# A change to a kernel

A Trainium2 kernel in Tile. Each change is traced through the code before it is run; then its result is given, and at the end why.

## The inputs

From the reference program:

~~~python
D_MODEL = 1024
BATCH = 1
SEQ = 512
DEPTH = 2
N_EVEN = (DEPTH + 1) // 2
N_ODD = DEPTH // 2
NORM_EPS = 1e-6
RG_WIDTH = D_MODEL
RG_HEADS = 8
RG_HEAD_DIM = RG_WIDTH // RG_HEADS
RG_CONV = 4
RG_C = 8.0
RG_CONV_LEFT = 2
SC_WIDTH = D_MODEL
SC_CONV = 3
SC_CONV_LEFT = 1
EVEN_IN = 2 * RG_WIDTH + 4 * SC_WIDTH
EVEN_MIX = RG_WIDTH + SC_WIDTH
GLA_HEADS = 4
GLA_KEY = D_MODEL // 2
GLA_VAL = D_MODEL
GLA_DK = GLA_KEY // GLA_HEADS
GLA_DV = GLA_VAL // GLA_HEADS
GLA_RANK = 16
GLA_NORMALIZER = 16.0
GLA_CHUNK = 64
ODD_IN = 2 * GLA_KEY + 2 * GLA_VAL + 2 * GLA_RANK
N_A_LAYERS = DEPTH // 2
N_B_LAYERS = DEPTH - N_A_LAYERS
HEAD_DIM = 64
SB_HEADS = D_MODEL // HEAD_DIM
NSA_HEADS = D_MODEL // HEAD_DIM
NSA_KV_HEADS = 4
NSA_GROUP = NSA_HEADS // NSA_KV_HEADS
N_BRANCHES = 3
ROPE_DIMS = HEAD_DIM // 4
ROPE_THETA = 500000.0
D_FF = -(-8 * D_MODEL // (3 * 256)) * 256
Q_BLOCK = 128
SEL_Q_BLOCK = 64
CMP_BLOCK = 32
CMP_STRIDE = 16
CMP_HIDDEN = 4 * HEAD_DIM
SEL_BLOCK = 64
def setup_inputs(seed=0):
    out = dict(first_inputs(seed))
    for name, value in second_inputs(seed + 1).items():
        if name != "x":
            out[name + "_2"] = value
    return out
def setup_inputs(seed=0):
    import zlib
    import numpy as np
    out = dict(_drawn_inputs(seed))
    spreads = {}
    factors = {'rg_gate_b': 8.0,
     'ffn1_norm_2': 8.0,
     'mix_norm_2': 6.218,
     'ffn2_norm_2': 8.0,
     'kv_norm_2': 8.0,
     'nsa_k_norm_2': 8.0,
     'cmp_pos_k_2': 8.0,
     'cmp_pos_v_2': 36.208,
     'nsa_q_norm_2': 8.0}
    for name, (base, spread) in spreads.items():
        noise = np.random.default_rng([zlib.crc32(name.encode()), seed]).standard_normal(out[name].shape)
        drawn = base * np.exp(spread * noise) if base else spread * noise
        out[name] = __import__('jax').numpy.asarray(drawn.astype(out[name].dtype))
    for name, factor in factors.items():
        out[name] = (out[name] * factor).astype(out[name].dtype)
    return out
~~~

## The kernel

This version passes the check below. Parts that the changes do not touch are left out, as marked.

~~~python
from contextlib import ExitStack
import numpy as np
import concourse.bass as bass
import concourse.tile as tile
from concourse import mybir
F32 = mybir.dt.float32
F32R = mybir.dt.float32r
AF = mybir.ActivationFunctionType
OP = mybir.AluOpType
AX = mybir.AxisListType
PSUM = bass.MemoryType.PSUM
T = 512
WS = 2
FULL = slice(None)
HALVES = [slice(0, 256), slice(256, 512)]
EPS = 1e-6
NEG = -1e30
_COLS = [
    ("even_pre", 8), ("even_post", 8), ("odd_pre", 8), ("odd_post", 8),
    ("ffn1_0", 8), ("ffn1_1", 8), ("mix_0", 8), ("mix_1", 8), ("ffn2_0", 8), ("ffn2_1", 8), ("kv", 8),
    ("conv_w", 32), ("conv_b", 8), ("sc_w", 24), ("gate_b", 32), ("lam", 16), ("b_gate", 8),
    ("pos_k", 16), ("pos_v", 16),
]
COL = {}
# ... lines 25 to 28 left out
NCOL = _n
_CC = [("ident", 128), ("one", 2), ("eps", 2), ("half", 2)]
_CG = [("low", 128), ("upp", 128), ("reset", 512)]
_CS = [("tri", 128), ("neg", 128), ("past", 128)]
_CN = [("causal", 512), ("cos", 32), ("sin", 32), ("ccos", 8), ("csin", 8), ("cmask", 128), ("anyv", 4), ("bmask", 4)]
def _offsets(cols):
    o, n = {}, 0
    for k, w in cols:
        o[k] = (n, w)
        n += w
    return o, n
class Table:
    def __init__(self, t, cols):
        self.t, (self.o, self.n) = t, _offsets(cols)
    def __getitem__(self, k):
        n, w = self.o[k]
        return self.t[:, n:n + w]
class Kernel:
    def __init__(self, tc, A, start=None, stop=None):
        self.tc, self.nc, self.A, self.start, self.stop = tc, tc.nc, A, start, stop
    def tmp(self, w=512, dt=F32, name="tmp"):
        return self.tp.tile([128, w], dt, tag="tmp" if dt == F32 else "tmpr", name=name)
    def wload(self, src, n=2048):
        nc = self.nc
        ws = self.sb.tile([128, n], F32, tag="ws", name="ws")
        wh = self.sb.tile([128, n], F32R, tag="wh", name="wh")
        wl = self.sb.tile([128, n], F32R, tag="wl", name="wl")
        with self.tc.high_priority():
            nc.sync.dma_start(ws, src)
            for a in range(0, n, 1024):
                b = min(a + 1024, n)
                nc.scalar.activation(wh[:, a:b], ws[:, a:b], AF.Copy)
                nc.vector.tensor_tensor(wl[:, a:b], ws[:, a:b], wh[:, a:b].bitcast(F32), OP.subtract)
        return wh, wl
    def mm3(self, ps, L, R, start, stop):
        mm = self.nc.tensor.matmul
        mm(ps, L[0], R[0], start=start, stop=False)
        mm(ps, L[0], R[1], start=False, stop=False)
        mm(ps, L[1], R[0], start=False, stop=stop)
    def hilo(self, src, hi, lo):
        self.nc.scalar.activation(hi, src, AF.Copy)
        self.nc.vector.tensor_tensor(lo, src, hi.bitcast(F32), OP.subtract)
    def proj(self, w, x, width=256, nk=8, ms=None):
        wh, wl = w
        ms = range(width // 128) if ms is None else ms
        out = [self.pj.tile([128, T], F32, tag="pj", name="pj") for _ in ms]
        for ps, m in zip(out, ms):
            for k in range(nk):
                s = slice(k * width + m * 128, k * width + m * 128 + 128)
                self.mm3(ps, (wh[:, s], wl[:, s]), (x[0][:, k, :], x[1][:, k, :]), k == 0, k == nk - 1)
        return out
    def proj_t(self, w, x, tt):
        wh, wl = w
        ps = self.pj.tile([128, 256], F32, tag="pj", name="pjt")
        s = slice(tt * 128, tt * 128 + 128)
        for k in range(8):
            c = slice(k * 256, k * 256 + 256)
            self.mm3(ps, (x[0][:, k, s], x[1][:, k, s]), (wh[:, c], wl[:, c]), k == 0, k == 7)
        return ps
    def sq_acc(self, N, src, m, s=FULL):
        nc = self.nc
        if m == 0:
            if s.start in (None, 0):
                N["acc"] = self.sb.tile([128, T], F32, tag="acc", name="acc")
            nc.scalar.activation(N["acc"][:, s], src, AF.Square)
        else:
            q = self.sb.tile([128, T], F32, tag="sq", name="sq")
            nc.scalar.activation(q[:, s], src, AF.Square)
            nc.gpsimd.tensor_tensor(N["acc"][:, s], N["acc"][:, s], q[:, s], OP.add)
    def rstd(self, N, s=FULL):
        nc = self.nc
        if s.start in (None, 0):
            N["R"] = self.sb.tile([128, T], F32, tag="R", name="R")
# ... lines 102 to 104 left out
        ps = self.pss.tile([128, T], F32, tag="ss", name="ss")[:, s]
        nc.tensor.matmul(ps, self.ones, ah, start=True, stop=False)
        nc.tensor.matmul(ps, self.ones, al, start=False, stop=True)
# ... lines 108 to 111 left out
    def newton(self, ms, y, t, table=True):
        nc = self.nc
        if table:
            nc.scalar.activation(y, ms, AF.Abs_reciprocal_sqrt)
        else:
            nc.scalar.activation(y, ms, AF.Ln)
            nc.scalar.activation(y, y, AF.Exp, scale=-0.5)
        nc.vector.tensor_tensor(t, ms, y, OP.mult)
        nc.vector.tensor_tensor(t, t, y, OP.mult)
        nc.vector.tensor_scalar(t, t, -0.5, 1.5, op0=OP.mult, op1=OP.add)
    def r_tok(self, R):
        nc = self.nc
        ps = self.pss.tile([128, 4, 128], F32, tag="ss", name="rt")
        for j in range(4):
            nc.tensor.transpose(ps[:, j, :], R[:, 128 * j:128 * j + 128], self.ident)
        r = self.sb.tile([128, 4], F32, tag="rtok", name="rtok")
        nc.vector.tensor_copy(r, ps[:, :, 0])
        return r
    def xg_new(self):
        return (self.sb.tile([128, 8, T], F32R, tag="xh", name="xh"),
                self.sb.tile([128, 8, T], F32R, tag="xl", name="xl"))
    def xg(self, xg, m, g, s=FULL):
        nc = self.nc
        gc = self.prm[:, COL[g] + m:COL[g] + m + 1]
        nc.scalar.activation(xg[0][:, m, s], self.h[m][:, s], AF.Copy, scale=gc)
        nc.vector.scalar_tensor_tensor(xg[1][:, m, s], self.h[m][:, s], gc, xg[0][:, m, s].bitcast(F32),
                                       op0=OP.mult, op1=OP.subtract)
    def finish(self, m, g, s=FULL):
        if g is None:
            self.nc.sync.dma_start(self.A["out"][:, m, s], self.h[m][:, s])
            return
        if m == 0 and s.start in (None, 0):
            self.xn, self.N = self.xg_new(), {}
        self.xg(self.xn, m, g, s)
        self.sq_acc(self.N, self.h[m][:, s], m, s)
    def post(self, N, x, tag, g, nxt, s):
        nc = self.nc
        for m in range(8):
            gc = self.prm[:, COL[g] + m:COL[g] + m + 1]
            t = self.tp.tile([128, 256], F32, tag=tag, name="xs")
            nc.sync.dma_start(t, x[:, m, s])
            h = self.h[m][:, s]
            nc.vector.scalar_tensor_tensor(h, h, gc, N["R"][:, s], op0=OP.mult, op1=OP.mult)
            nc.gpsimd.tensor_tensor(h, t, h, OP.add)
            self.finish(m, nxt, s)
    def out_post(self, chunks, Y, x, tag, g, nxt):
        nc = self.nc
        W, N = [self.wload(c) for c in chunks], {}
        A, B = HALVES
        def out(m, s):
            wh, wl = W[m // 4]
            ps = self.pj.tile([128, T], F32, tag="pj", name="y")
            for k in range(4):
                c = slice(k * 512 + m % 4 * 128, k * 512 + m % 4 * 128 + 128)
                self.mm3(ps[:, s], (wh[:, c], wl[:, c]), [t[:, s] for t in Y[k]], k == 0, k == 3)
            nc.vector.tensor_tensor(self.h[m][:, s], ps[:, s], self.h[m][:, s], OP.add)
            self.sq_acc(N, self.h[m][:, s], m, s)
# ... lines 169 to 179 left out
    def out_part(self, m, w, Y, first):
        wh, wl = w
        ps = self.pj.tile([128, T], F32, tag="pj", name="y")
        for k in range(4):
            c = slice(k * 512 + m % 4 * 128, k * 512 + m % 4 * 128 + 128)
            self.mm3(ps, (wh[:, c], wl[:, c]), Y[k], k == 0, k == 3)
        if first:
            self.nc.scalar.activation(self.h[m], ps, AF.Copy)
        else:
            self.nc.vector.tensor_tensor(self.h[m], ps, self.h[m], OP.add)
    def begin(self, ws, x):
        out = [[self.pj.tile([128, T], F32, tag="pj", name="pj") for _ in range(2)] for _ in ws]
# ... lines 192 to 203 left out
    def run(self):
        tc, nc, A = self.tc, self.nc, self.A
        with ExitStack() as stack:
            sb0 = stack.enter_context(tc.tile_pool(name="sb", bufs=1))
            self.dr = stack.enter_context(tc.tile_pool(name="dr", bufs=1, space=bass.MemoryType.DRAM))
# ... lines 209 to 211 left out
            cc = sb0.tile([128, _offsets(_CC)[1]], F32, name="cc")
            self.h = [sb0.tile([128, T], F32, name=f"h{m}") for m in range(8)]
            self.prm = sb0.tile([128, NCOL], F32, name="prm")
# ... lines 215 to 222 left out
            self.ones = sb0.tile([128, 128], F32R, name="ones")
# ... lines 224 to 242 left out
    def even(self):
        tc, nc, A, prm = self.tc, self.nc, self.A, self.prm
        x, N = self.xn, self.N
        def col(k, j):
            return prm[:, COL[k] + j:COL[k] + j + 1]
        with tc.tile_pool(name="ev", bufs=1, reuse_waits="tile") as p0, tc.tile_pool(name="evp", bufs=1, space=PSUM, reuse_waits="tile") as pp:
# ... lines 249 to 251 left out
            def et():
                return p.tile([128, T], F32, tag="et", name="et")
            sm = p.tile([128, 8, 16], F32, tag="sm", name="sm")
# ... lines 255 to 271 left out
            hb = p0.tile([128, 32], F32, name="hb")
            nc.vector.tensor_scalar(hb, prm[:, COL["gate_b"]:COL["gate_b"] + 32], 0.5, None, op0=OP.mult)
            def scaled(ps, dst):
                nc.vector.tensor_tensor(dst, ps, N["R"], OP.mult)
            def conv(pad, n, w, m, bias, out):
                if bias is None:
                    nc.vector.tensor_scalar(out, pad[:, 0:T], col(w, m), None, op0=OP.mult)
                else:
                    nc.vector.tensor_scalar(out, pad[:, 0:T], col(w, m), bias, op0=OP.mult, op1=OP.add)
                for k in range(1, n):
                    nc.vector.scalar_tensor_tensor(out, pad[:, k:k + T], col(w, 8 * k + m), out,
                                                   op0=OP.mult, op1=OP.add)
            def padded(left, n):
                t = p.tile([128, 516], F32, tag="pad", name="pad")
                nc.gpsimd.memset(t[:, 0:left], 0.0)
                nc.gpsimd.memset(t[:, left + T:T + n - 1], 0.0)
                return t
            def gates(c, gw, ua, ur, sz, yh, yl):
                ths, as_, tis = [], [], []
                t2 = p.tile([128, 2, T], F32, tag="e2", name="t2")
                for d in range(2):
                    for i in range(2):
                        ps = self.pj.tile([128, T], F32, tag="g", name="g")
# ... lines 295 to 319 left out
            def silu2(ps):
                z = et()
                scaled(ps, z)
                sz = p.tile([128, T], F32, tag="sz", name="sz")
                nc.scalar.activation(sz, z, AF.Tanh, scale=0.5)
                nc.vector.scalar_tensor_tensor(sz, sz, 1.0, z, op0=OP.add, op1=OP.mult)
                return sz
            Y = gw = None
            for i in range(4):
# ... lines 329 to 331 left out
                Y = [(p.tile([128, T], F32R, tag="yh", name="yh"), p.tile([128, T], F32R, tag="yl", name="yl"))
# ... lines 333 to 336 left out
                for m in range(2):
# ... lines 338 to 340 left out
                    ua = p.tile([128, T], F32, tag="ua", name="ua")
                    c = 2 * i + m
                    conv(pad, 4, "conv_w", c, col("conv_b", c), ua)
                    ur = (p.tile([128, T], F32R, tag="uar", name="uh"), p.tile([128, T], F32R, tag="uar", name="ul"))
# ... lines 345 to 383 left out
            self.resid = self.dr.tile([128, 8, T], F32, name="resid")
            for m in range(8):
                nc.sync.dma_start(self.resid[:, m, :], self.h[m])
    def odd(self):
        tc, nc, A, prm = self.tc, self.nc, self.A, self.prm
        x, N = self.xn, self.N
        with tc.tile_pool(name="od", bufs=1, reuse_waits="tile") as p0, \
                tc.tile_pool(name="odp", bufs=1, space=PSUM, reuse_waits="tile") as pp:
# ... lines 392 to 394 left out
            cg = p0.tile([128, _offsets(_CG)[1]], F32, name="cg")
# ... lines 396 to 398 left out
            def blocks(t):
                return t.rearrange("p (b t) -> p b t", t=128)
            def low_rank():
                wh, wl = self.wload(A["od_lr"], 256)
                ps = ps_.tile([128, T], F32, tag="pj", name="lr")
# ... lines 404 to 408 left out
                lrs = p0.tile([128, T], F32R, name="lrs")
# ... lines 410 to 412 left out
                ws = self.sb.tile([128, 2, T], F32, tag="ws", name="wgs")
# ... lines 414 to 417 left out
                wt = self.sb.tile([128, 2, T], F32R, tag="wh", name="wgh")
                wg = p0.tile([128, 2, T], F32R, name="wg")
# ... lines 420 to 423 left out
            def decay(h, d):
                ps = ps_.tile([128, T], F32, tag="z", name="z")
# ... lines 426 to 436 left out
                sm = p.tile([128, 3, 4], F32, tag="sm", name="sm")
# ... lines 438 to 445 left out
            def scaled(q, k, e, u):
                nc.vector.tensor_tensor(e, q, e, OP.mult)
                nc.vector.tensor_tensor(u, k, u, OP.mult)
                Q, K = ([p.tile([128, T], F32R, tag="tmpr", name="gq") for _ in range(2)] for _ in range(2))
                self.hilo(u, *K)
                self.hilo(e, *Q)
                return Q, K
            def scores(d, u, Q, K):
                pt = ps_.tile([128, 4, 128], F32, tag="c", name="kt")
                for j in range(4):
                    nc.tensor.transpose(pt[:, j, :], u[:, 128 * j:128 * j + 128], self.ident)
                KT = [p.tile([128, 4, 128], F32R, tag="tmpr", name="gt") for _ in range(2)]
                self.hilo(pt, *KT)
                ps = ps_.tile([128, 4, 128], F32, tag="c", name="A")
# ... lines 460 to 466 left out
            def states(d, KT, V, sm):
                S, out = None, {}
                order = [0, 1, 2, 3] if d == 0 else [3, 2, 1, 0]
                for a, j in enumerate(order[:3]):
                    ps = ps_.tile([128, 256], F32, tag="c", name="U")
                    self.mm3(ps, (KT[0][:, j, :], KT[1][:, j, :]), V[j], True, True)
                    Sn = p.tile([128, 256], F32, tag="S", name="S")
# ... lines 474 to 478 left out
                    S = Sn
                    n = order[a + 1]
                    f = sm[:, 0, n:n + 1]
                    Sh, Sl = (p.tile([128, 256], F32R, tag="Sh", name="Sh") for _ in range(2))
# ... lines 483 to 486 left out
            def values(h):
                w, V = self.wload(A["od_v"][h]), []
                for j in range(4):
                    ps = self.proj_t(w, x, j)
                    f = rt[:, j:j + 1]
                    vh, vl = (p.tile([128, 256], F32R, tag=t, name=t) for t in ("vh", "vl"))
                    nc.scalar.activation(vh, ps, AF.Copy, scale=f)
                    nc.vector.scalar_tensor_tensor(vl, ps, f, vh.bitcast(F32), op0=OP.mult, op1=OP.subtract)
                    V.append((vh, vl))
                return V
            def gate(h):
                w = self.wload(A["od_r"][h])
                gr = p.tile([128, 4, 256], F32, tag="gr", name="gr")
                for j in range(4):
                    ps = self.proj_t(w, x, j)
                    nc.vector.tensor_scalar(gr[:, j, :], ps, rt[:, j:j + 1], None, op0=OP.mult)
                nc.scalar.activation(gr, gr, AF.Silu)
                tc.keep_in_program_order(nc.scalar.preload_act_table_set("natural_log_exp_and_others"))
                nc.gpsimd.tensor_tensor(gr, gr, og[:, None, :].to_broadcast([128, 4, 256]), OP.mult)
                return gr
            def outputs(AT, V, Qs, Ss):
                st = p.tile([128, 4, 4], F32, tag="sm", name="st")
                pos = []
                for j in range(4):
                    if j % 2 == 0:
                        po = ps_.tile([128, 2, 256], F32, tag="o", name="o")
# ... lines 513 to 518 left out
                    sq = p.tile([128, 256], F32, tag="o", name="sq")
# ... lines 520 to 526 left out
            def gated(pos, y, gr):
                pt = [ps_.tile([128, 4, 128], F32, tag="c", name="ot") for _ in range(2)]
                for j in range(4):
                    o = p.tile([128, 256], F32, tag="o", name="o")
# ... lines 531 to 533 left out
                O = []
                for e in range(2):
                    oh = p.tile([128, 4, 128], F32R, tag="oh", name="oh")
                    ol = p.tile([128, 4, 128], F32R, tag="ol", name="ol")
# ... lines 538 to 540 left out
            def queries(hp):
# ... lines 542 to 544 left out
                for m in range(2):
                    q = p.tile([128, T], F32, tag="qk", name="q")
                    nc.vector.scalar_tensor_tensor(q, pq[m], 128.0 ** -0.5, N["R"], op0=OP.mult, op1=OP.mult)
                    qk.append([q])
                for m in range(2):
                    pk = self.proj(wk, x, ms=[m])[0]
                    k = p.tile([128, T], F32, tag="qk", name="k")
# ... lines 552 to 557 left out
            E = [decay(0, d) for d in range(2)]
            V = values(0)
            O = []
            for h in range(4):
# ... lines 562 to 570 left out
                AT = [p.tile([128, T], F32R, tag="tmpr", name="at") for _ in range(2)]
# ... lines 572 to 576 left out
                if h < 3:
                    E = [decay(h + 1, d) for d in range(2)]
                pos, y = outputs(AT, V, Q, Ss)
                if h < 3:
                    V = values(h + 1)
                O += gated(pos, y, gr)
                if h == 1:
# ... lines 584 to 587 left out
                    O = []
            self.out_post([A["od_out"][1, n] for n in range(2)], O, self.resid, "S", "odd_post", "ffn1_0")
    def sb_mixer(self):
        tc, nc, A = self.tc, self.nc, self.A
        x, N = self.xn, self.N
        with tc.tile_pool(name="sa", bufs=1, reuse_waits="tile") as p0, \
                tc.tile_pool(name="sap", bufs=1, space=PSUM, reuse_waits="tile") as pp:
# ... lines 595 to 597 left out
            cs = p0.tile([128, 384], F32, name="cs")
            nc.sync.dma_start(cs, A["cs"])
            csr = p0.tile([128, 256], F32R, name="csr")
            nc.vector.tensor_copy(csr, cs[:, :256])
            tri, neg = csr[:, :128], csr[:, 128:]
            O = []
            banks = [[(0, 0, 512)], [(1, 0, 384), (3, 384, 128)], [(2, 0, 256)]]
            place = {kb: (i, c, w) for i, bank in enumerate(banks) for kb, c, w in bank}
            def logs(q, kh, kl):
                zs, Ls = [], []
                for bank in banks:
                    W = sum(w for _, _, w in bank)
                    z = ps_.tile([128, T], F32, tag="z", name="z")
# ... lines 611 to 616 left out
                    u, L = (p.tile([128, T], F32, tag="tmp", name="lt") for _ in range(2))
# ... lines 618 to 624 left out
                    lh, ll = (p.tile([128, T], F32R, tag="tmpr", name="lr") for _ in range(2))
# ... lines 626 to 629 left out
            def rest(hd, V, zs, Ls):
                ws = []
                for bank, z in zip(banks, zs):
                    W = sum(w for _, _, w in bank)
# ... lines 634 to 641 left out
                    u = p.tile([128, T], F32, tag="wt", name="wt")
                    nc.scalar.activation(u[:, :W], z[:, :W], AF.Exp)
                    wh, wl = (p.tile([128, T], F32R, tag="wr", name="wr") for _ in range(2))
                    self.hilo(u[:, :W], wh[:, :W], wl[:, :W])
                    ws.append((wh, wl))
                o = ps_.tile([64, T], F32, tag="o", name="o")
# ... lines 648 to 652 left out
                if hd % 2 == 0:
                    O.append((p.tile([128, T], F32R, tag="oh", name="oh"), p.tile([128, T], F32R, tag="ol", name="ol")))
# ... lines 655 to 657 left out
            def st():
                return p.tile([128, T], F32R, tag="st", name="st")
            def values(i):
                w, V = self.wload(A["sb_v"][i]), []
                for j in range(4):
                    ps = self.proj_t(w, x, j)
                    f = rt[:, j:j + 1]
                    vh, vl = (p.tile([128, 256], F32R, tag=t, name=t) for t in ("vh", "vl"))
                    nc.scalar.activation(vh, ps, AF.Copy, scale=f)
                    nc.vector.scalar_tensor_tensor(vl, ps, f, vh.bitcast(F32), op0=OP.mult, op1=OP.subtract)
                    V.append((vh, vl))
                return V
            def pair(pr):
                w = self.wload(A["sb_qk"][pr])
                if pr == 0:
                    pq, pk = self.begin([w], x)[0]
                    tc.keep_in_program_order(nc.scalar.preload_act_table_set("natural_log_exp_and_others"))
                else:
                    pq, pk = self.proj(w, x)
                q, k = self.tmp(), self.tmp()
                nc.vector.scalar_tensor_tensor(q, pq, 0.125, N["R"], op0=OP.mult, op1=OP.mult)
                nc.vector.tensor_tensor(k, pk, N["R"], OP.mult)
                return self.stack(q, k, st)
            def out(hf):
                for n in range(2):
                    wh, wl = self.wload(A["sb_out"][hf, n])
                    for m in range(4):
                        ps = ps_.tile([128, T], F32, tag="pj", name="y")
                        for k in range(4):
                            s = slice(k * 512 + m * 128, k * 512 + m * 128 + 128)
                            self.mm3(ps, (wh[:, s], wl[:, s]), O[4 * hf + k], k == 0, k == 3)
                        h = self.h[4 * n + m]
                        nc.vector.tensor_tensor(h, ps, h, OP.add)
                        if hf:
                            self.finish(4 * n + m, "ffn2_0")
            P = pair(0)
# ... lines 694 to 696 left out
            for hd in range(16):
                cur = nxt
                if hd % 4 == 0:
                    V = Vn
                if hd < 15:
                    if hd % 2:
                        P = pair(hd // 2 + 1)
# ... lines 704 to 728 left out
    def bcast(self, pool, src, n, name):
        t = pool.tile([128, n], F32, name=name)
        self.nc.sync.dma_start(t, bass.AP(tensor=src.tensor, offset=src.offset, ap=[[0, 128], [1, n]]))
        return t
    def norm_rope(self, x, sq, groups, heads, gain, cos, sin, sm, rp):
        nc = self.nc
        n = groups * heads
        xv = x.rearrange("p t h d -> p (t h) d")
        nc.scalar.activation(sq, xv, AF.Square)
        ss, ms, y, t = (sm[:, j, :n] for j in range(4))
# ... lines 739 to 754 left out
    def heads_t(self, p, w, x, rt, gain, cos, sin):
        nc = self.nc
        xt = p.tile([128, 4, 4, 64], F32, tag="xt", name="xt")
# ... lines 758 to 760 left out
        sq = p.tile([128, 16, 64], F32, tag="xsq", name="xsq")
        sm = p.tile([128, 4, 16], F32, tag="sm", name="sm")
        rp = p.tile([128, 2, 4, 4, 8], F32, tag="rp", name="rp")
        self.norm_rope(xt, sq, 4, 4, gain, cos, sin, sm, rp)
        out = []
        for e in range(2):
            pt = self.pj.tile([128, 4, 128], F32, tag="t", name="pt")
# ... lines 768 to 771 left out
    def consts_n(self, p0):
        cn = p0.tile([128, _offsets(_CN)[1]], F32, name="cn")
        self.nc.sync.dma_start(cn, self.A["cn"])
        cn = Table(cn, _CN)
        return cn, cn["cos"].rearrange("p (t d) -> p t d", d=8), cn["sin"].rearrange("p (t d) -> p t d", d=8)
    def shared_kv(self):
        tc, nc, A, prm = self.tc, self.nc, self.A, self.prm
        x, N = self.xn, self.N
        pk = self.stack_.enter_context(tc.tile_pool(name="kvp", bufs=1))
        self.kc = [pk.tile([128, 128], F32R, name=f"kc{i}") for i in range(2)]
        self.vc = [pk.tile([128, 4, 64], F32R, name=f"vc{i}") for i in range(2)]
        self.ks = self.dr.tile([2, 2, 128, T], F32, name="ks")
        self.vs = self.dr.tile([2, 4, 128, 256], F32, name="vs")
        with tc.tile_pool(name="kv", bufs=1, reuse_waits="tile") as p0, tc.tile_pool(name="kvq", bufs=1, space=PSUM, reuse_waits="tile") as pp:
# ... lines 786 to 791 left out
            for i in range(2):
                w = self.wload(A["kv_w"][i])
                pm = self.proj(w, x) if i else self.begin([w], x)[0]
                xs = p.tile([128, 4, 544], F32, tag="xs", name="xs")
                nc.gpsimd.memset(xs[:, :, 511:544], 0.0)
                R = N["R"]
# ... lines 798 to 803 left out
            rt = self.r_tok(R)
            def values(br):
                w = self.wload(A["kv_w"][3 + 2 * br])
                for j in range(4):
                    ps = self.proj_t(w, x, j)
                    t = self.tmp(256)
                    nc.scalar.activation(t, ps, AF.Copy, scale=rt[:, j:j + 1])
                    nc.sync.dma_start(self.vs[br, j], t)
            def keys(br):
                w = self.wload(A["kv_w"][2 + 2 * br])
                for e, pt in enumerate(self.heads_t(p, w, x, rt, gains[1 + br], cos, sin)):
                    t = self.tmp()
                    nc.scalar.activation(t, pt, AF.Copy)
                    nc.sync.dma_start(self.ks[br, e], t)
            for i, kind in enumerate("kv"):
                values(i)
                xs = raw[i]
                ps = self.pj.tile([128, 256], F32, tag="hid", name="hid")
                for c in range(2):
                    w1 = self.wload(A[f"c{kind}_w1"][c])
                    for q in range(8):
# ... lines 825 to 827 left out
                        xh = p.tile([128, 4, 32], F32R, tag="xp", name="xph")
                        xl = p.tile([128, 4, 32], F32R, tag="xp", name="xpl")
# ... lines 830 to 836 left out
                pt = self.pj.tile([128, 2, 128], F32, tag="c", name="ht")
# ... lines 838 to 841 left out
                if kind == "k":
                    hh, hl = self.tmp(256, F32R), self.tmp(256, F32R)
                    self.hilo(pt.rearrange("p e n -> p (e n)"), hh, hl)
                    po = self.pj.tile([128, 64], F32, tag="c", name="kc")
                    for e in range(2):
                        s = slice(128 * e, 128 * e + 128)
                        self.mm3(po, (hh[:, s], hl[:, s]), w2[e], e == 0, e == 1)
                    kc, sq = self.tmp(128), self.tmp(64)
                    nc.vector.tensor_copy(kc[:, :64], po)
                    sm = p.tile([128, 4, 16], F32, tag="sm", name="smc")
                    rp = p.tile([128, 2, 1, 1, 8], F32, tag="rp", name="rpc")
                    k4 = kc[:, :64].rearrange("p (a b d) -> p a b d", a=1, b=1)
                    self.norm_rope(k4, sq[:, None, :], 1, 1, gains[0], cn["ccos"][:, None, :], cn["csin"][:, None, :],
                                   sm, rp)
                    nc.vector.tensor_copy(kc[:, 64:], kc[:, :64])
                    pc = self.pj.tile([128, 128], F32, tag="c", name="kct")
                    nc.tensor.transpose(pc, kc, self.ident)
                    self.hilo(pc, *self.kc)
                else:
                    hh = p.tile([128, 2, 4, 4, 32], F32R, tag="ht", name="hh")
                    hl = p.tile([128, 2, 4, 4, 32], F32R, tag="ht", name="hl")
# ... lines 863 to 865 left out
                    po = self.pj.tile([128, 4, 64], F32, tag="c", name="vc")
# ... lines 867 to 876 left out
    def nsa(self):
        tc, nc, A = self.tc, self.nc, self.A
        x, N = self.xn, self.N
        with tc.tile_pool(name="ns", bufs=1, reuse_waits="tile") as p0, \
                tc.tile_pool(name="nsp", bufs=1, space=PSUM, reuse_waits="tile") as pp:
            p = self.tp = Bufs(p0, {"tmp": 3, "tmpr": 6, "xt": 1, "xsq": 3, "sm": 2, "rp": 1, "qst": 8, "kst": 6, "v": 4,
                                    "sc": 3, "c1": 12, "oh": 1, "ol": 1})
            ps_ = self.pj = self.pss = Bufs(pp, {"pj": 2, "S": 2, "t": 2, "o": 1, "ss": 1})
            cn, cos, sin = self.consts_n(p0)
            qg = self.bcast(p0, A["q_norm"], 64, "qg")
            nc.vector.tensor_scalar(qg, qg, 0.125, None, op0=OP.mult)
            gates = p0.tile([128, 4, 48], F32, name="gates")
            def st(tag):
                return lambda: p.tile([128, T], F32R, tag=tag, name=tag)
            def gating():
                wh, wl = self.wload(A["ns_gate"], 384)
                ps = ps_.tile([128, T], F32, tag="pj", name="gate")
# ... lines 894 to 896 left out
                self.rstd(N)
                t = self.tmp()
                nc.scalar.activation(t[:48], ps[:48], AF.Copy)
                rt = self.r_tok(N["R"])
                pt = ps_.tile([128, 4, 48], F32, tag="pj", name="gt")
                for j in range(4):
                    nc.tensor.transpose(pt[:, j, :], t[:48, 128 * j:128 * j + 128], self.ident[:48, :48])
                for j in range(4):
                    nc.scalar.activation(gates[:, j, :], pt[:, j, :], AF.Sigmoid, scale=rt[:, j:j + 1])
                return rt
            def group(g):
                w = self.wload(A["ns_q"][g])
                qs = []
                for pt in self.heads_t(p, w, x, rt, qg, cos, sin):
                    qs += [t[0] for t in self.stack(pt, None, st("qst"))]
                ks, vs = [], []
                a = slice(64 * (g % 2), 64 * (g % 2) + 64)
                b = slice(64 - 64 * (g % 2), 128 - 64 * (g % 2))
                for br in range(2):
                    t = self.tmp()
                    nc.sync.dma_start(t[a], self.ks[br, g // 2, a])
                    kh, kl = st("kst")(), st("kst")()
                    nc.scalar.activation(kh[a], t[a], AF.Copy)
                    nc.scalar.activation(kh[b], t[a], AF.Copy)
                    nc.vector.tensor_tensor(kl[a], t[a], kh[a].bitcast(F32), OP.subtract)
                    nc.vector.tensor_tensor(kl[b], t[a], kh[a].bitcast(F32), OP.subtract)
                    ks.append((kh, kl))
                    t = self.tmp(256)
                    tv = t.rearrange("p (j d) -> p j d", j=4)
                    nc.sync.dma_start(tv, self.vs[br, :, :, 64 * g:64 * g + 64].rearrange("j p d -> p j d"))
                    v = [p.tile([128, 4, 64], F32R, tag="v", name="v") for _ in range(2)]
                    self.hilo(tv, *v)
                    vs.append(v)
                return qs, ks, vs
            def compressed(g, qs):
                sc = p.tile([128, T], F32, tag="sc", name="sc")
                for r in range(4):
                    ps = ps_.tile([128, T], F32, tag="S", name="Sc")
                    for i in range(2):
                        nc.tensor.matmul(ps[:32], self.kc[i][:, 32 * g:32 * g + 32], qs[r], start=i == 0, stop=i == 1)
                    nc.scalar.activation(sc[32 * r:32 * r + 32], ps[:32], AF.Copy)
                pt = ps_.tile([128, 4, 128], F32, tag="t", name="ct")
                for j in range(4):
                    nc.tensor.transpose(pt[:, j, :], sc[:, 128 * j:128 * j + 128], self.ident)
                pc = p.tile([128, 4, 4, 32], F32, tag="sc", name="pc")
                msk = cn["cmask"].rearrange("p (j n) -> p j n", j=4)[:, :, None, :].to_broadcast([128, 4, 4, 32])
                nc.vector.tensor_tensor(pc, pt.rearrange("p j (r n) -> p j r n", r=4), msk, OP.add)
                c1 = p.tile([128, 4, 16], F32, tag="c1", name="c1")
                mx, l, f = (c1[:, i, :] for i in range(3))
                pv = pc.rearrange("p j r n -> p (j r) n")
                nc.vector.tensor_reduce(mx, pv, AX.X, OP.max)
                nc.vector.tensor_tensor(pv, pv, mx[:, :, None].to_broadcast([128, 16, 32]), OP.subtract)
                nc.scalar.activation(pv, pv, AF.Exp)
                nc.vector.tensor_reduce(l, pv, AX.X, OP.add)
                nc.vector.reciprocal(f, l)
                f4 = f.rearrange("p (j r) -> p j r", r=4)
                nc.vector.tensor_tensor(f4, f4, gates[:, :, 4 * g:4 * g + 4], OP.mult)
                nc.vector.tensor_tensor(f4, f4, cn["anyv"][:, :, None].to_broadcast([128, 4, 4]), OP.mult)
                nc.vector.tensor_tensor(pv, pv, f[:, :, None].to_broadcast([128, 16, 32]), OP.mult)
                pt = ps_.tile([128, 4, 128], F32, tag="t", name="pct")
                for j in range(4):
                    nc.tensor.transpose(pt[:, j, :], pc[:, j].rearrange("p r n -> p (r n)"), self.ident)
                C = [p.tile([128, 4, 128], F32R, tag="sc", name="ch") for _ in range(2)]
                self.hilo(pt, *C)
                return C
            def weights(g, qb, br, G):
                qs, ks, _ = G
                nk = 128 * qb + 128
                P = []
                for r in range(4):
                    if r % 2 == 0:
                        p2 = p.tile([128, 2, T], F32, tag="xsq", name="P")
                    ps = ps_.tile([128, T], F32, tag="S", name="S")
                    for i in range(2):
                        nc.tensor.matmul(ps[:, :nk], qs[r][:, nk - 128:nk], ks[br][i][:, :nk], start=i == 0, stop=i == 1)
                    pr = p2[:, r % 2, :]
                    c1 = p.tile([128, 4], F32, tag="c1", name="c1s")
                    nc.vector.tensor_tensor_reduce(pr[:, :nk], ps[:, :nk], cn["causal"][:, T - nk:], 1.0, -3e38,
                                                   OP.add, OP.max, c1[:, 0:1])
                    nc.vector.tensor_scalar(c1[:, 1:2], c1[:, 0:1], -1.0, None, op0=OP.mult)
                    nc.scalar.activation(pr[:, :nk], pr[:, :nk], AF.Exp, bias=c1[:, 1:2], accum_out=c1[:, 2:3])
                    nc.vector.reciprocal(c1[:, 3:4], c1[:, 2:3])
                    gi = 16 * (br + 1) + 4 * g + r
                    nc.vector.tensor_tensor(c1[:, 3:4], c1[:, 3:4], gates[:, qb, gi:gi + 1], OP.mult)
                    nc.gpsimd.tensor_scalar(pr[:, :nk], pr[:, :nk], c1[:, 3:4], None, op0=OP.mult)
                    P.append(pr)
                return P
            def product(g, qb, br, G, P, C, o):
                of = o.rearrange("p r q -> p (r q)")
                if br == 0:
                    e = [self.tmp(dt=F32R) for _ in range(2)]
                    bm = cn["bmask"][:, :, None].to_broadcast([128, 4, 128])
                    for t, c in zip(e, C):
                        nc.gpsimd.tensor_tensor(t.rearrange("p (r q) -> p r q", r=4),
                                                c[:, qb:qb + 1, :].bitcast(F32).to_broadcast([128, 4, 128]), bm, OP.mult)
                    self.mm3(of, (self.vc[0][:, g, :], self.vc[1][:, g, :]), e, True, False)
                vh, vl = G[2][br]
                for kb in range(qb + 1):
                    pt = ps_.tile([128, 4, 128], F32, tag="t", name="pt")
                    for r in range(4):
                        nc.tensor.transpose(pt[:, r, :], P[r][:, 128 * kb:128 * kb + 128], self.ident)
                    th, tl = self.tmp(dt=F32R), self.tmp(dt=F32R)
                    self.hilo(pt.rearrange("p r q -> p (r q)"), th, tl)
                    self.mm3(of, (vh[:, kb, :], vl[:, kb, :]), (th, tl), False, br == 1 and kb == qb)
                if br == 1:
                    for e in range(2):
                        a = slice(64 * e, 64 * e + 64)
                        self.hilo(o[:, e::2, :], *[t[a, 2 * (g % 2):2 * (g % 2) + 2, 128 * qb:128 * qb + 128] for t in O])
            def out(hf):
                for n in range(2):
                    wh, wl = self.wload(A["ns_out"][hf, n])
                    for m in range(4):
                        ps = ps_.tile([128, T], F32, tag="pj", name="y")
                        for k in range(4):
                            s = slice(k * 512 + m * 128, k * 512 + m * 128 + 128)
                            self.mm3(ps, (wh[:, s], wl[:, s]), (O[0][:, k, :], O[1][:, k, :]), k == 0, k == 3)
                        h = self.h[4 * n + m]
                        nc.vector.tensor_tensor(h, ps, h, OP.add)
                        if hf:
                            self.finish(4 * n + m, "ffn2_1")
            rt = gating()
            G = Gn = group(0)
            C = Cn = compressed(0, G[0])
            steps = [(g, qb, br) for g in range(4) for qb in range(4) for br in range(2)]
            nxt = weights(*steps[0], G)
            O = o = None
            for i, (g, qb, br) in enumerate(steps):
                P = nxt
                if (qb, br) == (0, 0):
                    G, C = Gn, Cn
                    if g % 2 == 0:
                        O = [p.tile([128, 4, T], F32R, tag=t, name=t) for t in ("oh", "ol")]
# ... lines 1029 to 1034 left out
                if br == 0:
                    o = ps_.tile([64, 4, 128], F32, tag="o", name="o")
                product(g, qb, br, G, P, C, o)
                if (qb, br) == (3, 1) and g % 2:
                    out(g // 2)
    def ffn(self, f, nxt):
        tc, nc, A = self.tc, self.nc, self.A
        x, N = self.xn, self.N
        with tc.tile_pool(name=f"ffn{f}", bufs=1, reuse_waits="tile") as p0, \
                tc.tile_pool(name=f"ffnp{f}", bufs=1, space=PSUM, reuse_waits="tile") as pp:
            p = self.tp = Bufs(p0, {"uh": 6, "ul": 6, "ft": 6, "tmp": 4, "tmpr": 2})
            self.pj = self.pss = Bufs(pp, {"pj": 7, "ss": 1})
            c = 0
            for hf, n in ((0, 6), (1, 5)):
                U = []
                for j in range(n):
                    wa = self.wload(A[f"ffn_in{f}"][2 * c])
                    wb = self.wload(A[f"ffn_in{f}"][2 * c + 1])
                    uh = p.tile([128, 2, T], F32R, tag="uh", name="uh")
                    ul = p.tile([128, 2, T], F32R, tag="ul", name="ul")
                    pa, pb = self.begin([wa, wb], x) if c == 0 else (None, None)
                    for m in range(2):
                        a_ = pa[m] if pa else self.proj(wa, x, ms=[m])[0]
                        b_ = pb[m] if pb else self.proj(wb, x, ms=[m])[0]
                        a = p.tile([128, T], F32, tag="ft", name="a")
                        nc.vector.tensor_tensor(a, a_, N["R"], OP.mult)
                        s = p.tile([128, T], F32, tag="ft", name="s")
                        nc.scalar.activation(s, a, AF.Silu)
                        u = p.tile([128, T], F32, tag="ft", name="u")
                        nc.vector.tensor_tensor(u, b_, s, OP.mult)
                        self.hilo(u, uh[:, m, :], ul[:, m, :])
                    U.append((uh, ul))
                    c += 1
                for m in range(8):
                    wh, wl = self.wload(A[f"ffn_out{f}{hf}"][m], 256 * n)
                    ps = self.pj.tile([128, T], F32, tag="pj", name="y")
# ... lines 1071 to 1074 left out
                    t = p.tile([128, T], F32, tag="ft", name="yt")
# ... lines 1076 to 1079 left out
class Flow:
    def __init__(self):
        self.q, self.debt = [], 0.0
    def add(self, key, cost, fn, *args):
        self.q.append((key, cost, fn, args))
    def pop(self):
        _, cost, fn, args = self.q.pop(0)
        self.debt -= cost
        fn(*args)
    def fill(self, us):
        self.debt += us
        while self.debt > 0 and self.q:
            self.pop()
        self.debt = min(self.debt, 0.0)
    def need(self, key):
        while any(k == key for k, *_ in self.q):
            self.pop()
class Bufs:
    def __init__(self, pool, bufs):
        self.pool, self.bufs = pool, bufs
    def tile(self, shape, dt, tag, name):
        return self.pool.tile(shape, dt, tag=tag, name=name, bufs=self.bufs[tag])
def _cols(w, width=256):
    k, n = w.shape
    return w.reshape(k // 128, 128, n // width, width).transpose(2, 1, 0, 3).reshape(n // width, 128, -1)
def _feat(v):
    return v.reshape(-1, 128).T
def _rope(pos):
    inv = np.power(np.float32(500000.0), -np.arange(0, 16, 2, dtype=np.float32) / np.float32(16))
    ang = pos.astype(np.float32)[:, None] * inv.astype(np.float32)[None, :]
    return np.cos(ang).astype(np.float32), np.sin(ang).astype(np.float32)
def _constants():
# ... lines 1112 to 1117 left out
    cs = np.concatenate([-1.0 * upp, -np.ones((128, 128)), np.where(p[:, None] < p[None, :], 0.0, NEG)], 1)
    causal = np.zeros((128, 512))
    causal[:, 384:] = np.where(p[None, :] <= p[:, None], 0.0, NEG)
    t = np.arange(4)[None, :] * 128 + p[:, None]
    cos, sin = _rope(t.reshape(-1))
# ... lines 1123 to 1125 left out
    cn = np.concatenate([
        causal, cos.reshape(128, 32), sin.reshape(128, 32), np.tile(ccos, (4, 1)), np.tile(csin, (4, 1)),
        np.where(valid, 0.0, NEG).reshape(128, 128), valid.any(-1), p[:, None] // 32 == np.arange(4)[None, :]], 1)
    return {k: np.ascontiguousarray(v, dtype=np.float32) for k, v in
            (("cc", cc), ("cg", cg), ("cs", cs), ("cn", cn))}
def arrays(I):
    I = {k: np.asarray(v) for k, v in I.items()}
# ... lines 1133 to 1183 left out
def kernel(**inputs):
    import concourse.bacc as bacc
    from concourse.bass_utils import run_bass_kernel_spmd
    a = {f"in_{k}": v for k, v in arrays(inputs).items()}
    nc = bacc.Bacc("TRN2", target_bir_lowering=False, num_devices=1)
    A = {k[3:]: nc.dram_tensor(k, v.shape, mybir.dt.from_np(v.dtype), kind="ExternalInput").ap() for k, v in a.items()}
    A["out"] = nc.dram_tensor("out", (128, 8, T), F32, kind="ExternalOutput").ap()
    with tile.TileContext(nc) as tc:
        Kernel(tc, A).run()
    r = run_bass_kernel_spmd(nc, [a], core_ids=[0])
    y = np.asarray(r.results[0]["out"])
    return np.ascontiguousarray(y.transpose(2, 1, 0).reshape(1, T, 1024))
~~~

## The check

Each version is built for the chip and then run in the instruction-level simulator with its race detector on. The run must end, and the outputs must be finite and agree with the reference within bounds. A version can fail by a data race, a semaphore race, a deadlock, NaN or inf, wrong values, a read of memory that it has not written, or a refusal by the build. The simulator fills memory that was never written with NaN and refuses most reads of bytes that still belong to an earlier tile. Tile gives a tile its slot at its first write; tiles of one tag take their slots in the order in which the code first writes them, while other ready work may be reordered; a deadlock over slots is found when the kernel is built.

## Change 1, to the kernel above

~~~diff
--- before.py
+++ after.py
@@ -879,9 +879,9 @@
         x, N = self.xn, self.N
         with tc.tile_pool(name="ns", bufs=1, reuse_waits="tile") as p0, \
                 tc.tile_pool(name="nsp", bufs=1, space=PSUM, reuse_waits="tile") as pp:
-            p = self.tp = Bufs(p0, {"tmp": 3, "tmpr": 6, "xt": 1, "xsq": 3, "sm": 2, "rp": 1, "qst": 8, "kst": 6, "v": 4,
-                                    "sc": 3, "c1": 12, "oh": 1, "ol": 1})
-            ps_ = self.pj = self.pss = Bufs(pp, {"pj": 2, "S": 2, "t": 2, "o": 1, "ss": 1})
+            p = self.tp = Bufs(p0, {"tmp": 3, "tmpr": 5, "xt": 1, "P": 2, "sm": 2, "rp": 1, "qst": 8, "kst": 6, "v": 4,
+                                    "sc": 3, "c1": 4, "oh": 1, "ol": 1}, {"xsq": "P"})
+            ps_ = self.pj = self.pss = Bufs(pp, {"pj": 2, "S": 2, "t": 2, "o": 2}, {"ss": "o"})
             cn, cos, sin = self.consts_n(p0)
             qg = self.bcast(p0, A["q_norm"], 64, "qg")
             nc.vector.tensor_scalar(qg, qg, 0.125, None, op0=OP.mult)
@@ -962,25 +962,24 @@
             def weights(g, qb, br, G):
                 qs, ks, _ = G
                 nk = 128 * qb + 128
-                P = []
+                P = p.tile([128, 4, T], F32, tag="P", name="P")
+                c1 = p.tile([128, 4, 4], F32, tag="c1", name="c1s")
+                mx, ng, l, f = (c1[:, i, :] for i in range(4))
                 for r in range(4):
-                    if r % 2 == 0:
-                        p2 = p.tile([128, 2, T], F32, tag="xsq", name="P")
                     ps = ps_.tile([128, T], F32, tag="S", name="S")
                     for i in range(2):
                         nc.tensor.matmul(ps[:, :nk], qs[r][:, nk - 128:nk], ks[br][i][:, :nk], start=i == 0, stop=i == 1)
-                    pr = p2[:, r % 2, :]
-                    c1 = p.tile([128, 4], F32, tag="c1", name="c1s")
-                    nc.vector.tensor_tensor_reduce(pr[:, :nk], ps[:, :nk], cn["causal"][:, T - nk:], 1.0, -3e38,
-                                                   OP.add, OP.max, c1[:, 0:1])
-                    nc.vector.tensor_scalar(c1[:, 1:2], c1[:, 0:1], -1.0, None, op0=OP.mult)
-                    nc.scalar.activation(pr[:, :nk], pr[:, :nk], AF.Exp, bias=c1[:, 1:2], accum_out=c1[:, 2:3])
-                    nc.vector.reciprocal(c1[:, 3:4], c1[:, 2:3])
-                    gi = 16 * (br + 1) + 4 * g + r
-                    nc.vector.tensor_tensor(c1[:, 3:4], c1[:, 3:4], gates[:, qb, gi:gi + 1], OP.mult)
-                    nc.gpsimd.tensor_scalar(pr[:, :nk], pr[:, :nk], c1[:, 3:4], None, op0=OP.mult)
-                    P.append(pr)
-                return P
+                    nc.vector.tensor_tensor_reduce(P[:, r, :nk], ps[:, :nk], cn["causal"][:, T - nk:], 1.0, -3e38,
+                                                   OP.add, OP.max, mx[:, r:r + 1])
+                nc.vector.tensor_scalar(ng, mx, -1.0, None, op0=OP.mult)
+                for r in range(4):
+                    nc.scalar.activation(P[:, r, :nk], P[:, r, :nk], AF.Exp, bias=ng[:, r:r + 1], accum_out=l[:, r:r + 1])
+                nc.vector.reciprocal(f, l)
+                gi = 16 * (br + 1) + 4 * g
+                nc.vector.tensor_tensor(f, f, gates[:, qb, gi:gi + 4], OP.mult)
+                for r in range(4):
+                    nc.vector.tensor_scalar(P[:, r, :nk], P[:, r, :nk], f[:, r:r + 1], None, op0=OP.mult)
+                return [P[:, r, :] for r in range(4)]
             def product(g, qb, br, G, P, C, o):
                 of = o.rearrange("p r q -> p (r q)")
                 if br == 0:
@@ -1077,27 +1076,11 @@
                     nc.vector.tensor_tensor(self.h[m], self.h[m], t, OP.add)
                     if hf:
                         self.finish(m, nxt)
-class Flow:
-    def __init__(self):
-        self.q, self.debt = [], 0.0
-    def add(self, key, cost, fn, *args):
-        self.q.append((key, cost, fn, args))
-    def pop(self):
-        _, cost, fn, args = self.q.pop(0)
-        self.debt -= cost
-        fn(*args)
-    def fill(self, us):
-        self.debt += us
-        while self.debt > 0 and self.q:
-            self.pop()
-        self.debt = min(self.debt, 0.0)
-    def need(self, key):
-        while any(k == key for k, *_ in self.q):
-            self.pop()
 class Bufs:
-    def __init__(self, pool, bufs):
-        self.pool, self.bufs = pool, bufs
+    def __init__(self, pool, bufs, same={}):
+        self.pool, self.bufs, self.same = pool, bufs, same
     def tile(self, shape, dt, tag, name):
+        tag = self.same.get(tag, tag)
         return self.pool.tile(shape, dt, tag=tag, name=name, bufs=self.bufs[tag])
 def _cols(w, width=256):
     k, n = w.shape
~~~

### Trace

1. The hunks.
- Hunk 1, `nsa` pools. SBUF: `tmpr` 6→5, `xsq`:3 replaced by `P`:2 with alias xsq→P, `c1` 12→4. PSUM: `o` 1→2, `ss` aliased to `o`.
- Hunk 2, `weights`: one `P` tile [128,4,512] replaces two [128,2,512] tiles; one `c1` tile [128,4,4] replaces four [128,4] tiles; statistics are batched over r; the final scale moves from GpSimd to VectorE.
- Hunk 3: `Flow` is deleted; `Bufs` gains `same`, and `tile` maps the tag.

2. Tag lookup. `tag = self.same.get(tag, tag)` maps before `self.bufs[tag]`, so "xsq" finds `P`:2 and "ss" finds `o`:2. Two-argument callers, such as `Bufs(pp, {"pj": 7, "ss": 1})` in `ffn`, get an empty map and keep their tags. No printed line names `Flow`; the left-out lines of `run` and the other phases cannot be checked for it.

3. PSUM banks. Before: pj 2 + S 2 + t 2 + o 1 + ss 1 = 8. After: 2+2+2+2 = 8, the count that the Trainium skill, "PSUM — Partial Sum Buffer", gives per partition. Tag `o` now holds `ss` [128,512] fp32, `rt` [128,4,128] and `o` [64,4,128], each 2048 B, one bank.

Can the new occupants block each other? In `gating`, `rstd(N)` takes one slot, `r_tok` the second. `rt` is released by `nc.vector.tensor_copy(r, ps[:, :, 0])`. The first `o` is written afterwards, in `product(0,0,0)`, and reuses the slot of `ss`, whose readers stand in `rstd` (lines 108 to 111, left out), earlier in program order. `out` calls `finish`, which reaches `xg` and `sq_acc` and allocates no PSUM.

Does a recycled bank carry stale written-bits? The first matmul on each `o` is `self.mm3(of, ..., e, True, False)`, with start set and covering 64 partitions × 512 columns. Every later matmul adds on bits that this one set.

4. SBUF space, per partition. Before: xsq 3 × 4096 = 12288 B, tmpr 6 × 2048 = 12288 B, c1 12 × 256 = 3072 B (sized by the [128,4,16] tile of `compressed`); sum 27648 B. After: P 2 × 8192 = 16384 B, tmpr 5 × 2048 = 10240 B, c1 4 × 256 = 1024 B; sum 27648 B. Growth is 0 B.

5. Tag `P` with two slots. `nxt = weights(*steps[0], G)` before the loop, `P = nxt` inside it, so the weights of step i+1 are issued in the left-out lines 1029 to 1034, ahead of `product` of step i. Those lines also produce `Gn` and `Cn`; their order is not visible.

Prologue: `group(0)` calls `heads_t`, whose `sq` takes slot 0 and is written by `AF.Square` in `norm_rope`, with its readers inside that function. `weights(0,0,0)` takes slot 1. Trip 0: `weights(0,0,1)` takes slot 0, free once `sq` is read; `product(0,0,0)` reads slot 1. Trip 1: the new `P` needs slot 1, freed by the transposes of trip 0, which come earlier in program order. Two tiles live at most.

Group boundary: is a third tile wanted while two are held?
- At i = 7, (0,3,1), `weights(1,0,0)` needs `Gn`, so `group(1)` precedes it. If `group(1)` stands in this trip, `P7` holds one slot and `sq` takes the slot of `P6`, released by `product(6)`. `P8` then takes the slot of `sq`. No cycle.
- If `group(g+1)` stood in an earlier trip after `weights(i+1)` and before `product(i)`, `sq` would wait on `product(i)`'s transposes, which stand later. The printed counts bear on this: `"qst": 8` holds four or more stacks per group, `"v": 4` holds exactly the 2 × 2 tiles of one group, and `vs[0]` is read up to step 6, `vs[1]` up to step 7. New `v` tiles therefore already wait on later products, which Tile resolves by reordering. In the same way `product(i)` needs nothing from `group(g+1)`: it reads `P`, `C`, `G[2][br]`, `self.vc`, `cn["bmask"]` and `self.ident`, works through `tmpr` pairs, `t` banks and `o`, and writes `O` at br = 1. The `t` tiles of `heads_t` would be first written before those of `product(i)`, in code order, and they depend on `sq`. That order would close a cycle: `sq` → slot of `P_i` → `product(i)` transposes → `t` order → `heads_t` transposes → `sq`.

Does the old count speak to that placement? The old scheme held two `xsq` tiles per step in three slots: `P_i` held two, the first of `P_{i+1}` the third, the second waited on `product(i)`. An `sq` written after those would have waited on `product(i)` too and closed the same cycle, in code that builds. So that placement is excluded by the constant `"xsq": 3`. With `sq` ahead of `weights(i+1)`, the old peak was two plus `sq`; the new peak is `P_i` plus `sq`, which fits two slots. Last trip, i = 31: no prefetch remains, one tile live.

6. Tag `c1`, four slots. One tile per `weights` call and one per `compressed` call. Each is last read inside its own call: `f[:, r:r + 1]` in the scale loop, or `f[:, :, None]` in `compressed`. Nothing returned refers to `c1`, so no slot outlives its call.

7. Tag `tmpr`, five slots. `product` with br = 0 takes the pair `e`, last read by the opening `mm3`. Then one pair `th, tl` per kb. For qb = 3: tiles 1–2 `e`, 3–4 kb 0, 5–6 kb 1; tile 6 needs a slot of the pair `e`, released by the opening `mm3`, whose inputs are `e` and `vc`. Each pair is consumed before the next is needed, so two slots would suffice for progress. `stack` and `rstd` may take further tiles in left-out lines.

8. Who writes the new names? `mx[:, r]` is the accumulator output of `tensor_tensor_reduce`, for r = 0..3, so all four columns exist before `tensor_scalar(ng, mx, -1.0, ...)`. `l[:, r]` comes from `accum_out`, all four before `reciprocal(f, l)`. `P[:, r, :nk]` is written by the reduce; `product` reads columns up to 128·qb + 128 = nk: 128 at qb = 0, 512 at qb = 3. Columns past nk stay unread. The `S` banks are released by each reduce, which waits on no later `S` tile.

9. Values. Old index: 16(br+1) + 4g + r. New slice `gi:gi + 4` from 16(br+1) + 4g, column r matching head r. Largest: br = 1, g = 3, columns 44..47 of 48. The causal diagonal is 0.0, so each row has a finite maximum and `l` ≥ 1; the reciprocal is finite.

10. Operands and ordering. The reduce has one PSUM input. The new VectorE `tensor_scalar` works in place on identical ranges with a [128,1] fp32 SBUF pointer scalar, all from partition 0. Its neighbour `tensor_tensor(f, f, gates...)` writes `f` just before. The Trainium skill, "VectorE: DVE Perf Modes", warns that such a scalar is read stale without a semaphore; this code stands outside any critical section, so Tile tracks the `c1` read-after-write and inserts the wait. The removed GpSimd instruction carried no hand-written wait.

11. Weighing. Space is equal to the byte, banks stay at 8, the arithmetic is unchanged, and every read has a writer. The riskiest new access is `sq` sharing the two `P` slots at a group boundary; the old count `"xsq": 3` excludes the one order that would cycle, and `product(i-1)` frees the slot otherwise. The residual risk is a slot deadlock through `tmpr` or `P` in left-out lines. The version is expected to pass.

Verdict before the run: it passes the check (chance of passing: 77 in 100).

### Result

The version passed the check.

## Why change 1 passed

A near version deadlocked:

~~~text
DeadlockException: Deadlock detected!
Tile wh_18412 (needed by I-18415, InstActivation from kernel.py::60) is waiting for a slot of tag 'wh' (without tag= or offset=, a tile's tag is its name) of pool 'sb' (bufs=2); all of that tag's slots are held by wh_17258, wh_17668.
Tile t_17232 (needed by I-17235, InstTensorTensor from kernel.py::119) is waiting for a slot of tag 'tmp' of pool 'ns' (bufs=2); all of that tag's slots are held by ms_17230, y_17231.
Tile ws_19064 (needed by I-19067, InstDMACopy from kernel.py::57) is waiting for a slot of tag 'ws' (without tag= or offset=, a tile's tag is its name) of pool 'sb' (bufs=2); all of that tag's slots are held by ws_18411, ws_19000.
[cut]
~~~

From that version to this one:

~~~diff
--- before.py
+++ after.py
@@ -880,5 +880,5 @@
         with tc.tile_pool(name="ns", bufs=1, reuse_waits="tile") as p0, \
                 tc.tile_pool(name="nsp", bufs=1, space=PSUM, reuse_waits="tile") as pp:
-            p = self.tp = Bufs(p0, {"tmp": 2, "tmpr": 6, "xt": 1, "P": 2, "sm": 2, "rp": 1, "qst": 8, "kst": 6, "v": 4,
+            p = self.tp = Bufs(p0, {"tmp": 3, "tmpr": 5, "xt": 1, "P": 2, "sm": 2, "rp": 1, "qst": 8, "kst": 6, "v": 4,
                                     "sc": 3, "c1": 4, "oh": 1, "ol": 1}, {"xsq": "P"})
             ps_ = self.pj = self.pss = Bufs(pp, {"pj": 2, "S": 2, "t": 2, "o": 2}, {"ss": "o"})
~~~

The tightest place was the slot budget of pool `ns`. `P` at 2 × 8192 B costs 4096 B more than `xsq` at 3 × 4096 B. Cutting `c1` from 12 to 4 returns 2048 B, and the other 2048 B of an even total come from either `tmp` or `tmpr`.

The near version took them from `tmp`, `"tmp": 2`. `gating` calls `self.rstd(N)`, whose left-out lines are the likely caller of `newton(self, ms, y, t, ...)` with three `tmp` tiles; the message names line 119, in `newton`. The instruction `nc.vector.tensor_tensor(t, ms, y, OP.mult)` reads `ms` and `y` while it first writes `t`. The message shows the cycle: t_17232, needed by I-17235, waits for a slot of tag 'tmp', both held by ms_17230 and y_17231, which that same instruction reads. The waits on `wh` and `ws` are likely its consequences. The build found it, so no program came out.

The rule comes from the code and the message: a tag needs at least as many slots as one instruction holds tiles of it, here three. This version keeps `"tmp": 3`, as the passing kernel did, and sets `"tmpr": 5`. In `product` each pair, `e` or `th, tl`, is last read by its own `self.mm3`, so five slots give progress. A chip run of this version: not run.

The trace in hindsight. Step 7 decided the `tmpr` cut; steps 3 and 4 recount to 8 banks and 27648 B. The trace never examined `tmp`, whose count of 3 is the exact minimum that `newton` needs; the change left it alone. Step 5 rested on left-out lines of the step loop and on an inference from `"xsq": 3` about where `group(g+1)` stands. Steps 2, 3 and 7 rested on left-out lines of `run`, `rstd` and `stack`. The pass settles these doubts for the build: no slot cycle through `P`, `tmpr` or `o`, and no executed use of `Flow`.

To carry over. When a change pays for a larger tile by lowering a tag's `bufs`, count the tiles of that tag that one instruction holds at once, including in shared helpers such as `newton`, whose operands the caller takes from `self.tp`. Here `tmp` needs three.
